# A change to a kernel

A Trainium2 kernel in Tile. Each change is traced through the code before it is run; then its result is given, and at the end why.

## The inputs

From the reference program:

~~~python
D_MODEL = 1024
BATCH = 1
SEQ = 1024
DEPTH = 2
GRID_W = 64
Q_BLOCK = 128
HEAD_DIM = 64
EPS = 1e-6
ROPE_THETA = 10000.0
A_HEADS = 8
A_KV_HEADS = 2
A_GROUPS = A_HEADS // A_KV_HEADS
A_Q = A_HEADS * HEAD_DIM
A_KV = A_KV_HEADS * HEAD_DIM
A_OUT = A_Q
B_HEADS = 8
B_NOPE = 64
B_ROPE = 32
B_V = 64
B_Q_LORA = 256
B_KV_LORA = 128
B_OUT = B_HEADS * B_V
C_HEADS = 16
C_KV_HEADS = 4
C_GROUPS = C_HEADS // C_KV_HEADS
C_Q = C_HEADS * HEAD_DIM
C_KV = C_KV_HEADS * HEAD_DIM
WINDOW = 128
EVEN_IN = A_Q + 2 * A_KV + A_OUT + B_Q_LORA + B_KV_LORA + B_ROPE + B_OUT
EVEN_MIX = A_OUT + B_OUT
ODD_IN = C_Q + 2 * C_KV + C_Q
ODD_MIX = C_Q
N_EVEN = (DEPTH + 1) // 2
N_ODD = DEPTH // 2
kernel_name = "hybrid_gqa_mla_swa_adaln_encoder"
_drawn_inputs = setup_inputs
def setup_inputs(seed: int = 0) -> dict:
    key = jax.random.key(seed)
    ks = jax.random.split(key, 20)
    f32 = jnp.float32
    nrm = lambda k, shape, s: jax.random.normal(k, shape, f32) * s
    gain = lambda k, shape: 1.0 + 0.02 * jax.random.normal(k, shape, f32)
    return {
        "x": nrm(ks[0], (BATCH, SEQ, D_MODEL), 1.0),
        "c": nrm(ks[1], (BATCH, D_MODEL), 1.0),
        "norm_w": gain(ks[2], (DEPTH, D_MODEL)),
        "ada_w": nrm(ks[3], (DEPTH, D_MODEL, 3 * D_MODEL), 0.02),
        "ada_b": nrm(ks[4], (DEPTH, 3 * D_MODEL), 0.02),
        "even_w_in": nrm(ks[5], (N_EVEN, D_MODEL, EVEN_IN), D_MODEL ** -0.5),
        "a_q_norm": gain(ks[6], (N_EVEN, HEAD_DIM)),
        "a_k_norm": gain(ks[7], (N_EVEN, HEAD_DIM)),
        "b_q_lora_norm": gain(ks[8], (N_EVEN, B_Q_LORA)),
        "b_kv_lora_norm": gain(ks[9], (N_EVEN, B_KV_LORA)),
        "b_w_uq": nrm(ks[10], (N_EVEN, B_Q_LORA, B_HEADS * (B_NOPE + B_ROPE)), B_Q_LORA ** -0.5),
        "b_w_uk": nrm(ks[11], (N_EVEN, B_KV_LORA, B_HEADS, B_NOPE), B_KV_LORA ** -0.5),
        "b_w_uv": nrm(ks[12], (N_EVEN, B_KV_LORA, B_HEADS, B_V), B_KV_LORA ** -0.5),
        "even_w_out": nrm(ks[13], (N_EVEN, EVEN_MIX, D_MODEL), EVEN_MIX ** -0.5),
        "odd_w_in": nrm(ks[14], (N_ODD, D_MODEL, ODD_IN), D_MODEL ** -0.5),
        "c_sink": nrm(ks[15], (N_ODD, C_HEADS), 0.5),
        "odd_w_out": nrm(ks[16], (N_ODD, ODD_MIX, D_MODEL), ODD_MIX ** -0.5),
        "final_norm": gain(ks[17], (D_MODEL,)),
    }
def setup_inputs(seed=0):
    import zlib
    import numpy as np
    out = dict(_drawn_inputs(seed))
    spreads = {}
    factors = {'norm_w': 8.0,
     'ada_b': 4.305,
     'a_q_norm': 8.0,
     'a_k_norm': 8.0,
     'b_q_lora_norm': 8.0,
     'b_kv_lora_norm': 8.0,
     'b_w_uq': 3.52,
     'b_w_uk': 3.677,
     'c_sink': 8.0,
     'final_norm': 2.876}
    for name, (base, spread) in spreads.items():
        noise = np.random.default_rng([zlib.crc32(name.encode()), seed]).standard_normal(out[name].shape)
        drawn = base * np.exp(spread * noise) if base else spread * noise
        out[name] = __import__('jax').numpy.asarray(drawn.astype(out[name].dtype))
    for name, factor in factors.items():
        out[name] = (out[name] * factor).astype(out[name].dtype)
    return out
~~~

## The kernel

This version passes the check below. Parts that the changes do not touch are left out, as marked.

~~~python
import heapq
from contextlib import ExitStack, contextmanager
import numpy as np
import concourse.bass as bass
import concourse.tile as tile
from concourse import mybir
from concourse.masks import make_identity
from concourse._compat import with_exitstack
F32 = mybir.dt.float32
F32R = mybir.dt.float32r
AF = mybir.ActivationFunctionType
ALU = mybir.AluOpType
AX = mybir.AxisListType
PSUM = bass.MemoryType.PSUM
DRAM = bass.MemoryType.DRAM
P = 128
D = 1024
T = 1024
NT = T // P
KC = D // P
HD = 64
EPS = 1e-6
BSCALE = 96.0 ** -0.5
FAR = 1e30
C_NW, C_BSH, C_BSC, C_BG, C_QLG, C_KVG, C_FN, C_C = 0, 16, 32, 48, 64, 66, 67, 75
# ... lines 26 to 48 left out
C2_EARLY = 4
W2_ENG = ("act", "dve")
WS_AT = {3: ((0, 0),), 4: ((0, 1),), 5: ((0, 2),), 6: ((0, 3),), 7: ((0, 4),), 8: ((0, 5),), 9: ((1, 0),), 10: ((1, 1),), 11: ((1, 2),), 12: ((1, 3),), 13: ((1, 4),), 14: ((1, 5),)}
WS_SHIFT = 0
LO_POOL = ((0, 0, 1, 0, 1), (0, 0, 0, 0, 0))
T_POOL = (((0, 0), (0, 0), (1, 1), (1, 1)), ((0, 0), (0, 0), (1, 1), (1, 1)))
L0_AT = (("b603"), ("b613"), ("b703"), ("b711"))
B_AT = (14, 13, 14, 15, 15, 15, 19, 19, 22, 23, 27, 27, 23)
PRIO = {"red": 0, "exp": 0, "hi": 0, "lo": 0, "fin": 0, "hi1": 0, "lo1": 0}
# ... lines 58 to 69 stand in the diff
F_FIRST = ((0, "12"), (1, "12"), (0, "3"), (1, "3"), (0, "6745"), (1, "6745"))
F_ORDER = "1627543"
F_BLOCK = {"1": ("A", 0, 0), "2": ("A", 0, 1), "4": ("A", 1, 1), "5": ("S", 1), "6": ("S", 2), "7": ("S", 3), "3": ("S", 4)}
F_CHUNKS = ((0, 3), (3, 6), (6, 9))
F_EARLY = 10
FS_AT = tuple((14 + k, k // 6, k % 6) for k in range(18))
def ft_of(f):
    return dict(k=0, q=2, g=10, G=10)[f[0]] + f[1]
SLOPES = [float(np.float32(2.0) ** np.float32(-8.0 * k / 16)) for k in range(1, 17)]
POW = [2.0 ** -((k + 1) // 2) for k in range(1, 17)]
class VP:
# ... lines 81 to 88 left out
    def rearrange(self, *a, **kw):
        return VP(self.rec, self.key, self.chain + (("rearrange", a, kw),))
    def unsqueeze(self, *a):
        return VP(self.rec, self.key, self.chain + (("unsqueeze", a, {}),))
    def broadcast_to(self, *a):
        return VP(self.rec, self.key, self.chain + (("broadcast_to", a, {}),))
# ... lines 95 to 102 left out
class Recorder:
# ... lines 104 to 106 left out
    def __init__(self, nc, tc, psum, caps, window=400, reserve=None):
# ... lines 108 to 112 left out
        R = self
# ... lines 114 to 122 left out
        before = self.base, self.shift
# ... lines 124 to 133 left out
    def tile(self, pool, shape, dt, name, tag):
        t = pool.tile(shape, dt, name=name, tag=tag)
        self.tag_of[t.tensor.name] = (tag, 1)
        return t
# ... lines 138 to 165 left out
        o.i, o.eng, o.after = len(self.ops), eng, self.after_now if eng == "PE" else None
# ... lines 167 to 170 left out
        for v, wr, name, reg, n, parts, ap in regs:
# ... lines 172 to 197 left out
        ps = any(isinstance(r[0], VP) for r in regs)
# ... lines 199 to 228 left out
    def run(self):
# ... lines 230 to 352 left out
        while started < N or ev:
            for e in engs:
# ... lines 355 to 359 left out
                while h:
                    pr, i = heapq.heappop(h)
# ... lines 362 to 372 left out
                    if e == "SP" or (o.call[0].__name__ == "dma_start"):
# ... lines 374 to 377 left out
                        src = o.call[2].get("in_")
# ... lines 379 to 441 left out
    def moved(self, seq, moves):
        for kind, i, j in moves:
# ... lines 444 to 447 left out
            group, todo = {i}, [i]
# ... lines 449 to 461 left out
        left, seen, before = {}, set(), dict(self.bank_of)
# ... lines 463 to 502 left out
    def peaks(self, tag="u", top=12):
# ... lines 504 to 509 left out
        ev = sorted([(i, 0, t) for t, i in first.items()] + [(i, 1, t) for t, i in last.items()])
        n, out = 0, []
        for i, k, t in ev:
            if k == 0:
                n += self.tag_of[t][1] if tag == bass.MemoryType.PSUM else 1
                out.append((n, i, t))
            else:
                n -= self.tag_of[t][1] if tag == bass.MemoryType.PSUM else 1
# ... lines 518 to 524 stand in the diff
    const = ctx.enter_context(tc.tile_pool(name="const", bufs=1))
    smp = ctx.enter_context(tc.tile_pool(name="smp", bufs=SM_BUFS))
    uap = ctx.enter_context(tc.tile_pool(name="uap", bufs=UA_BUFS))
    up = ctx.enter_context(tc.tile_pool(name="up", bufs=U_BUFS))
    dr = ctx.enter_context(tc.tile_pool(name="dr", bufs=1, space=DRAM))
    psp = ctx.enter_context(tc.tile_pool(name="psp", bufs=1, space=PSUM))
    psum = psp.tile([P, 4096], F32, name="psum")
    ident = const.tile([P, P], F32, name="ident")
    make_identity(tc.nc, ident)
# ... lines 534 to 538 left out
    def U(name, dt=F32):
        return rec.tile(up, [P, 1024], dt, name, "u")
    def UR(name):
        return U(name, F32R)
    def ST(name):
        return U(name)
    def SM(name):
        return rec.tile(smp, [P, 16], F32, name, "sm")
    def UA(name, p=P):
        return rec.tile(uap, [p, 512], F32, name, "ua")
    def PA(name):
        return rec.bank(1, name)
    PV = PT = PA
    def PS(name):
        return rec.bank(2, name)
    def behind(ins, mark):
        ins.after = mark
        return ins
    @contextmanager
    def issue_after(mark):
        before = rec.after_now
# ... lines 560 to 562 left out
    def load(o, i, mark=None):
        return behind(nc.sync.dma_start(out=o, in_=i), mark)
    def f(ap):
        return ap.bitcast(F32)
    def hi_pool(o, i, s=1.0):
        nc.gpsimd.tensor_scalar(o, i, s, 0.0, op0=ALU.mult, op1=ALU.add)
    def sub(o, a, b):
        nc.vector.tensor_tensor(out=o, in0=a, in1=b, op=ALU.subtract)
    def mm3(ps, L, R, start, stop, **kw):
        first = mm(ps, lhsT=L[0], rhs=R[0], start=start, stop=False, **kw)
        mm(ps, lhsT=L[0], rhs=R[1], start=False, stop=False, **kw)
        mm(ps, lhsT=L[1], rhs=R[0], start=False, stop=stop, **kw)
        return first
# ... lines 576 to 582 left out
    def rstd_of(ss, n, width):
        v = SM("v")
        nc.gpsimd.tensor_scalar(v[:, :width], ss, 1.0 / n, EPS, op0=ALU.mult, op1=ALU.add)
        r = SM("r")
        nc.gpsimd.tensor_tensor(out=r[:, :width], in0=v[:, :width], in1=mhalf[:, :width], op=ALU.pow)
        return r
    def transposes(outs, ins, last):
        order = [last] + [j for j in range(len(ins)) if j != last] if last is not None else range(len(ins))
        m_ = None
        for j in order:
            with issue_after(m_):
                t_ = nc.tensor.transpose(out=outs(j), in_=ins[j], identity=ident)
            if last is not None:
                m_ = m_ or t_
# ... lines 597 to 605 left out
        pt = PT(f"cb{j}")
# ... lines 607 to 619 left out
    def warm(n, mark):
        pt = PT(f"warm{mark.i}")
        with rec.at(shift=5000), issue_after(mark):
            for _ in range(n):
                nc.tensor.transpose(out=pt[:, 0:P], in_=ident, identity=ident)
    if WARM[0]:
        warm(WARM[0], rec.ops[-2])
    def ada_sum(o, src, scale, first, name, mark, late=None):
        s = U(name)
        load(s, src, mark)
        behind(nc.vector.tensor_tensor_reduce(out=s, in0=s, in1=cb, scale=scale, scalar=first, op0=ALU.mult,
                                              op1=ALU.add, accum_out=o), late)
    def ada_mods(l, kc, mark=None, late=None):
        k = 8 * l + kc
        for j in range(2):
            scale, first = (0.5, cols[:, C_BSH + k:C_BSH + k + 1]) if j else (nwh[:, k:k + 1], a0[:, k:k + 1])
            ada_sum(mods[:, 2 * k + j:2 * k + j + 1], ada_t[l * 24 + 8 * (1 - j) + kc], scale, first, f"ada{l}{kc}{j}",
                    mark, late)
    def ada_gate(l, b, mark=None):
        for t in range(4 * b, 4 * b + 4):
            k = 8 * l + t
            ada_sum(gcol[:, k:k + 1], ada_t[l * 24 + 16 + t], 0.25, g0[:, k:k + 1], f"adag{l}{t}", mark)
    def A_col(l, kc):
        return mods[:, 16 * l + 2 * kc:16 * l + 2 * kc + 1]
    def sh_col(l, kc):
        return mods[:, 16 * l + 2 * kc + 1:16 * l + 2 * kc + 2]
    def add_squares(acc, src, first, name, eng):
        if first:
            nc.scalar.activation(acc, src, AF.Square)
            return
# ... lines 650 to 656 stand in the diff
        for k, acc in enumerate(accs):
            pt = PA(f"st{name}")
            for j in range(nt):
                m_ = nc.tensor.transpose(out=pt[:, j * P:(j + 1) * P], in_=acc[:, j * P:(j + 1) * P], identity=ident)
            ss = SM("ss")
# ... lines 662 to 670 stand in the diff
            warm(WARM[1], m_)
        r = SM("r")
        marks["rstd", name] = nc.gpsimd.tensor_tensor(out=r[:, 0:nt], in0=v, in1=mhalf[:, 0:nt], op=ALU.pow)
        prs = [PA(f"rb{name}{k}") for k in range(2 if twice else 1)]
        for pr in prs:
            for j in range(nt):
                m_ = nc.tensor.transpose(out=pr[:, j * P:(j + 1) * P], in_=r[:, j:j + 1].broadcast_to([P, P]),
                                         identity=ident)
        if name == "x0" and WARM[2]:
            warm(WARM[2], m_)
        return [pr[:, 0:n] for pr in prs] if twice else pr[:, 0:n]
    def rows_copy(pr, name):
        rb = U(f"rb{name}")[:, 0:pr.proto().shape[1]]
        nc.scalar.copy(rb, pr)
        return rb
    def modulate(l, kc, src, rb, hl, way, keep=None):
        h, lo = hl
        if way == "normed":
            nc.scalar.activation(h, src, AF.Identity, bias=sh_col(l, kc), scale=A_col(l, kc))
            nc.scalar.activation(src, src, AF.Identity, bias=sh_col(l, kc), scale=A_col(l, kc))
            sub(lo, src, f(h))
        elif way == "pool":
            nc.gpsimd.tensor_tensor(out=src, in0=src, in1=rb, op=ALU.mult)
            nc.scalar.activation(h, src, AF.Identity, bias=sh_col(l, kc), scale=A_col(l, kc))
            nc.gpsimd.tensor_scalar(src, src, A_col(l, kc), sh_col(l, kc), op0=ALU.mult, op1=ALU.add)
            sub(lo, src, f(h))
        else:
            if way == "psum":
                t = PA(f"md{l}{kc}")
                nc.vector.scalar_tensor_tensor(out=t, in0=src, scalar=A_col(l, kc), in1=rb, op0=ALU.mult, op1=ALU.mult)
                src = t
            else:
                nc.vector.scalar_tensor_tensor(out=src, in0=src, scalar=A_col(l, kc), in1=rb, op0=ALU.mult,
                                               op1=ALU.mult)
            nc.scalar.activation(h, src, AF.Identity, bias=sh_col(l, kc))
            nc.vector.scalar_tensor_tensor(out=lo, in0=src, scalar=sh_col(l, kc), in1=f(h), op0=ALU.add, op1=ALU.subtract)
            if keep is not None:
                nc.scalar.activation(keep, src, AF.Identity, bias=sh_col(l, kc))
    def wload(ws, ncol, name, hi_eng="pool", mark=None, lo_eng="dve"):
        res = []
        for j, w in enumerate(ws):
            n = w.shape[-1]
            s = U(f"{name}s{j}")
            load(s[:, :n], w, mark)
            h, l = UR(f"{name}h{j}"), UR(f"{name}l{j}")
            if hi_eng == "pool":
                hi_pool(h[:, :n], s[:, :n])
            else:
                nc.scalar.copy(h[:, :n], s[:, :n])
            if lo_eng == "pool":
                nc.gpsimd.tensor_tensor(out=l[:, :n], in0=s[:, :n], in1=f(h[:, :n]), op=ALU.subtract)
            else:
                sub(l[:, :n], s[:, :n], f(h[:, :n]))
            for k in range(n // ncol):
                res.append((h[:, k * ncol:(k + 1) * ncol], l[:, k * ncol:(k + 1) * ncol]))
        return res
    def alloc_hT(l, half):
        H = [UR(f"hT{l}{half}h{k}") for k in range(4)]
        L = [UR(f"hT{l}{half}l{k}") for k in range(4)]
        return [(H[k // 2][:, (k % 2) * 512:(k % 2 + 1) * 512], L[k // 2][:, (k % 2) * 512:(k % 2 + 1) * 512])
                for k in range(KC)]
    def hslice(hT, kc, i):
        h, l = hT[i // 4][kc]
        o = (i % 4) * P
        return h[:, o:o + P], l[:, o:o + P]
    xT = {}
    marks = {}
    def chunk(t, kc):
        return t[kc // 2][:, (kc % 2) * 512:(kc % 2 + 1) * 512]
    def xT_half(half):
# ... lines 741 to 752 left out
        else:
            eng = nc.vector if SQ_ENG[0] == "dve" else nc.gpsimd
            for k2 in range(4):
                load(xT[half][k2], xt[half, k2])
                add_squares(acc, xT[half][k2], k2 == 0, f"sq{half}{k2}", eng)
            eng.tensor_tensor(out=acc[:, 0:512], in0=acc[:, 0:512], in1=acc[:, 512:1024], op=ALU.add)
        return rstd_rows([acc[:, 0:512]], f"x{half}")
    hT0 = [alloc_hT(0, 0), alloc_hT(0, 1)]
# ... lines 761 to 764 left out
    c1 = {}
    def c1_part(i, w, kcs):
        if i not in c1:
            c1[i] = PA(f"c1_{i}")
        for kc in kcs:
            m_ = mm3(c1[i][:, :416], hslice(hT0, kc, i), w[kc - kcs[0]], kc == 0, kc == KC - 1)
            if kc == kcs[0]:
                marks["c1", i, kc // 4] = m_
    def c1_end(i):
        ps = c1[i]
        v3 = ps[:, 128:256].rearrange("p (g d) -> p g d", g=2)
        hi = VA[i // 4][:, i % 4, :, 0, :]
        nc.scalar.copy(karaw[:, i, :], ps[:, 0:128])
        nc.scalar.copy(ckvraw[:, i, :], ps[:, 256:384])
        nc.scalar.copy(krraw[:, i * 32:(i + 1) * 32], ps[:, 384:416])
        nc.scalar.copy(hi, v3)
        sub(VA[i // 4][:, i % 4, :, 1, :], v3, f(hi))
    qz = [U(f"qz{p}").rearrange("p (t c) -> p t c", t=8) for p in range(4)]
    c3 = {}
    def c3_part(i, w, kcs):
        if i not in c3:
            c3[i] = PA(f"c3_{i}")
        for kc in kcs:
            m_ = mm3(c3[i], hslice(hT0, kc, i), w[kc - kcs[0]], kc == 0, kc == KC - 1)
            if kc == 0:
                marks["c3", i] = m_
        return m_
# ... lines 792 to 817 stand in the diff
            if b < 0:
                for kc in (-2 - 2 * b, -1 - 2 * b):
                    ada_mods(l, kc, m0)
            else:
                ada_gate(l, b, m0)
    ada_place = [tuple(a) if isinstance(a, (tuple, list)) else a for a in ADA_AT]
    def ada_at(place, m0):
        for step, a in enumerate(GS_AT):
            if a == place:
                gate_sums(step, m0)
        for n, a in enumerate(ada_place):
            if a == place:
                ada_fill(n, m0)
# ... lines 831 to 833 left out
    for kc in range(KC):
        ada_mods(0, kc, late=marks["rstd", "x0"])
        c = chunk(xT[0], kc)
        nc.vector.tensor_tensor(out=c, in0=c, in1=rb0 if kc else rp0, op=ALU.mult)
        if kc % 2 == 0:
            w1 += wload([w_c1[kc // 2]], 416, f"w1{kc // 2}", hi_eng=START_ENG[0], lo_eng=START_ENG[1])
            w3 += wload([w_c3[kc // 2]], 512, f"w3{kc // 2}", hi_eng=START_ENG[2], lo_eng=START_ENG[3])
        modulate(0, kc, chunk(xT[0], kc), None, hT0[0][kc], "normed")
        if kc == 0:
            rb0 = rows_copy(rp0, "x0")
        for i in range(E1):
# ... lines 845 to 856 stand in the diff
    for half in range(2):
        for k2 in range(4):
            nc.sync.dma_start(out=h_sp[half, k2], in_=xT[half][k2])
    rows_g = const.tile([P, 144], F32, name="rows_g")
    nc.sync.dma_start(out=rows_g, in_=rows_d[:, 0:144].partition_broadcast(P)[:, 0])
    tabs = ST("tabs")
    nc.sync.dma_start(out=tabs, in_=tabs_d[:, 0:1024])
    relt = const.tile([P, 768], F32, name="relt")
    load(relt, tabs_d[:, 1536:2304])
# ... lines 866 to 869 left out
    def gain_tables(r0, name):
# ... lines 871 to 873 left out
        nc.gpsimd.tensor_tensor(out=tc_, in0=CCv, in1=g.unsqueeze(1).broadcast_to([P, 8, 64]), op=ALU.mult)
        ts_ = t[:, 512:1024].rearrange("p (t b s e) -> p t b s e", t=8, b=2, s=2)
        gv = g.rearrange("p (b s e) -> p b s e", b=2, s=2)
        for s in range(2):
            nc.gpsimd.tensor_tensor(out=ts_[:, :, :, s, :], in0=SSv[:, :, :, s, :],
                                    in1=gv[:, :, 1 - s, :].unsqueeze(1).broadcast_to([P, 8, 2, 16]), op=ALU.mult)
# ... lines 880 to 882 left out
    def norm_rope_a(x, tab, name, half, eng):
        w = U(f"nr{name}{half}")
        h4 = slice(4 * half, 4 * half + 4)
# ... lines 886 to 888 left out
        nc.scalar.activation(t1_, x, AF.Square)
        ss = SM(f"ss{name}")
        nc.vector.tensor_reduce(out=ss[:, 0:8].rearrange("p (t g) -> p t g", t=4),
                                in_=t1_.rearrange("p t (g d) -> p t g d", g=2), axis=AX.X, op=ALU.add)
        r = rstd_of(ss[:, 0:8], HD, 8)
        x4 = x.rearrange("p t (g d) -> p t g d", g=2)
        eng.tensor_tensor(out=x4, in0=x4, op=ALU.mult, in1=r[:, 0:8].rearrange("p (t g) -> p t g", t=4)
                          .unsqueeze(3).broadcast_to([P, 4, 2, 64]))
# ... lines 897 to 905 left out
    khh = [UR(f"khh{g}") for g in range(2)]
    kll = [UR(f"kll{g}") for g in range(2)]
    def k_stack_a(half):
        norm_rope_a(karaw, ktab, "k", half, nc.vector)
        pt = PT(f"kaT{half}")
        for j in range(4):
            nc.tensor.transpose(out=pt[:, j * P:(j + 1) * P], in_=karaw[:, half * 4 + j, :], identity=ident)
        c = slice(half * 512, half * 512 + 512)
        for g in range(2):
            r = slice(g * 64, g * 64 + 64)
            q = slice(64 - g * 64, 128 - g * 64)
            nc.scalar.copy(khh[g][r, c], pt[r, :])
            nc.scalar.copy(khh[g][q, c], pt[r, :])
        for g in range(2):
            r = slice(g * 64, g * 64 + 64)
            q = slice(64 - g * 64, 128 - g * 64)
            sub(kll[g][r, c], pt[r, :], f(khh[g][r, c]))
            sub(kll[g][q, c], pt[r, :], f(khh[g][q, c]))
    k_stack_a(0)
    norm_rope_a(qz[0], qtab, "q0", 0, nc.vector)
    with issue_after(m_):
# ... lines 927 to 935 stand in the diff
        ada_at(("c1", i), marks["c1", i, 0])
    for i in range(4, NT):
        c3_part(i, w3, range(KC))
        c3_end(i)
        ada_at(("c3", i), marks["c3", i])
    kr_sp = dr.tile([P, 256], F32, name="kr_sp")
    nc.sync.dma_start(out=kr_sp, in_=krraw[:, 0:256])
    k_stack_a(1)
    norm_rope_a(qz[0], qtab, "q0", 1, nc.vector)
# ... lines 945 to 953 stand in the diff
        w = U("latw")
        wv = w.rearrange("p (t c) -> p t c", t=8)
        nc.scalar.activation(wv, ckvraw, AF.Square)
        ss = SM("sskv")
        nc.vector.tensor_reduce(out=ss[:, 0:8], in_=wv, axis=AX.X, op=ALU.add)
        r = rstd_of(ss[:, 0:8], 128, 8)
        nc.vector.tensor_tensor(out=ckvraw, in0=ckvraw, in1=r[:, 0:8].unsqueeze(2).broadcast_to([P, 8, 128]),
                                op=ALU.mult)
        ckvT = U("ckvT")
        for half in range(2):
            pt = PT(f"ckvTp{half}")
# ... lines 965 to 987 stand in the diff
        nc.vector.scalar_tensor_tensor(out=o, in0=o, scalar=sign, in1=ps, op0=ALU.add, op1=ALU.mult)
# ... lines 989 to 996 stand in the diff
        return [(H[k // 2][:, (k % 2) * 512:(k % 2 + 1) * 512], L[k // 2][:, (k % 2) * 512:(k % 2 + 1) * 512])
                for k in range(4)]
    def combine(b11, b21, b12, b22, name, engs):
        nv, ng = nc.vector, nc.gpsimd
        E = lambda c: ng if c == "p" else nv
        for eng, o, a, b in ((engs[0], b22, b12, b22), (engs[1], b12, b12, b11), (engs[2], b11, b11, b22),
                             (engs[3], b21, b21, b11)):
            for j in range(2):
                E(eng).tensor_tensor(out=o[j], in0=a[j], in1=b[j], op=ALU.subtract)
        T = {}
        for n, o, eng in (("6", b11, engs[4]), ("7", b22, engs[5]), ("4", b21, engs[6]), ("5", b12, engs[7])):
            H, L = two(f"{name}{n}h"), two(f"{name}{n}l")
            for j in range(2):
                nc.scalar.copy(H[j], o[j])
# ... lines 1011 to 1017 stand in the diff
        if 2 * d >= len(g_stream) or d in g_doubles:
            return
        s = U(f"wg{d}s")
        todo = g_stream[2 * d:2 * d + 2]
        blocks_ = []
# ... lines 1023 to 1043 stand in the diff
            d[n // 2] = U(f"{name}{n // 2}")
        return d[n // 2][:, (n % 2) * 512:(n % 2) * 512 + 512]
    def g_step(at=None):
        k = g_step.k
        g_step.k += 1
        n, p = g_stream[k]
        fa, fb = G_PAIRS[n]
        h, l = g_doubles[k // 2]
        W = [[t[:, (k % 2) * 512 + kc * P:(k % 2) * 512 + (kc + 1) * P] for t in (h, l)] for kc in range(4)]
        bank = n, {"1": "X", "2": "X", "3": "K", "6": "Y", "7": "Y", "4": "Y", "5": "Z"}[p]
        first = bank not in gbank
        if first:
            gbank[bank] = PA(f"g{n}{bank[1]}")
        ps = gbank[bank]
        for kc in range(4):
            with issue_after(at):
                m_ = mm3(ps, W[kc], gTT[p][kc], first and kc == 0, kc == 3, skip_group_check=True)
            if kc == 0:
                m0 = m_
        t0 = keep_of(gk0, n, "gk0")
# ... lines 1064 to 1070 stand in the diff
            t1 = keep_of(gk1, n, "gk1")
            nc.vector.tensor_tensor(out=ps, in0=ps, in1=t0, op=ALU.subtract)
            nc.vector.tensor_tensor(out=t1, in0=t1, in1=ps, op=ALU.subtract)
# ... lines 1074 to 1102 stand in the diff
        S = PS(f"S{name}")
        first = None
        for b in range(2):
            m_ = qk(S[:, b * 512:(b + 1) * 512], b)
            first = first or m_
        marks[name] = first
        nm = SM("nm")
        with rec.at(shift=PRIO["red"]):
            nc.vector.tensor_reduce(out=nm[:, 0:1], in_=S, axis=AX.X, op=ALU.max, negate=True)
        pt = U(f"P{name}")
        sm = SM("sm")
        with rec.at(shift=PRIO["exp"]):
            nc.scalar.activation(pt, S, AF.Exp, bias=nm[:, 0:1], accum_out=sm[:, 0:1])
        r = SM("rs")
# ... lines 1117 to 1119 left out
    def pv_step(Ps, V, acc, kt, name):
        pt = PT(f"T{name}{kt}")
        transposes(lambda j: pt[:, j * P:(j + 1) * P], [Ps[j][:, kt * P:(kt + 1) * P] for j in range(4)], T_LAST)
        hl = UR(f"hl{name}{kt}")
        with rec.at(shift=PRIO["hi"]):
            nc.scalar.copy(hl[:, 0:512], pt)
        with rec.at(shift=PRIO["lo"]):
            sub(hl[:, 512:1024], pt, f(hl[:, 0:512]))
        mm(acc, lhsT=V, rhs=hl[:, 0:512], start=(kt == 0), stop=False)
        return mm(acc, lhsT=V, rhs=hl[:, 512:1024], start=False, stop=(kt == NT - 1))
    def pv_final(acc, og, gate, h, half):
        r = slice((h % 2) * 64, (h % 2) * 64 + 64)
        c = slice(half * 512, half * 512 + 512)
        tmp = UA(f"ot{h}{half}", 64)
        nc.scalar.copy(tmp, acc[64:128, :])
# ... lines 1135 to 1163 left out
    def q_stack_a(p, mark=None):
# ... lines 1165 to 1174 left out
        for half in range(2):
# ... lines 1176 to 1204 left out
    for h in range(8):
        for half in range(2):
            g = h // 4
            def qk_of(j, h=h, half=half, g=g):
                def qk(ps, b):
                    i = half * 4 + j
                    q = Qa[h][:, i * P:(i + 1) * P]
                    m_ = mm(ps, lhsT=q, rhs=khh[g][:, b * 512:(b + 1) * 512], start=True, stop=False)
# ... lines 1213 to 1215 left out
            groupsA.append(dict(
                name=f"a{h}{half}", h=h, half=half, qk=qk_of,
                V=lambda kt, g=g: VA[kt // 4][:, kt % 4, g, :, :].rearrange("p s d -> p (s d)"),
                og=lambda p=h // 2: og_get(("0", p)), gate=lambda p=h // 2: gT["0", p],
                done=(lambda p=h // 2: og_done(("0", p), p)) if h % 2 and half else (lambda: None)))
    B = {}
    def b_start(mark):
# ... lines 1223 to 1233 left out
        ckvT, cqT = lat[0], lat[1:]
# ... lines 1235 to 1264 left out
        for half in range(2):
# ... lines 1266 to 1276 left out
    def b_qrope():
        CTv, STv = rope["C"], rope["S"]
        zs = [U(f"qrz{j}").rearrange("p (t c) -> p t c", t=4) for j in range(2)]
        for i in range(NT):
            ps = PA(f"qr{i}")
            for k in range(2):
                w = [a[:, 512:768] for a in B["uq"][k]]
                L = [a[:, i * P:(i + 1) * P] for a in B["cq"][k]]
# ... lines 1285 to 1297 left out
        for hb in range(2):
            h, l = U(f"qrh{hb}"), U(f"qrl{hb}")
            for half in range(2):
                pt = PT(f"qrT{hb}{half}")
                for j in range(4):
                    nc.tensor.transpose(out=pt[:, j * P:(j + 1) * P], in_=zs[half][:, j, hb * P:(hb + 1) * P],
                                        identity=ident)
# ... lines 1305 to 1310 left out
    def b_values(hb):
        for k2 in range(4):
            VB[hb, k2] = UR(f"VB{hb}{k2}").rearrange("p (t h s d) -> p t h s d", t=2, h=4, s=2)
        for kt in range(NT):
            ps = PA(f"vb{hb}{kt}")
            L = [a[:, kt * P:(kt + 1) * P] for a in B["ckv"]]
            R = [a[:, 512 + hb * 256:512 + hb * 256 + 256] for a in B["ukv"]]
# ... lines 1318 to 1322 left out
    q1, q2, k2 = {}, {}, {}
# ... lines 1324 to 1328 left out
    def b_heads(p, half):
# ... lines 1330 to 1335 left out
        ps = PA(f"kn{p}{half}")
        L = [a[:, p * P:(p + 1) * P] for a in B["ukv"]]
        R = [a[:, c] for a in B["ckv"]]
# ... lines 1339 to 1345 left out
        ps = PA(f"qn{p}{half}")
        for k in range(2):
            L = [a[:, p * P:(p + 1) * P] for a in B["uq"][k]]
            R = [a[:, c] for a in B["cq"][k]]
# ... lines 1350 to 1356 left out
    for h in range(8):
        for half in range(2):
            def qk_of(j, h=h, half=half):
                def qk(ps, b):
                    i = slice((half * 4 + j) * P, (half * 4 + j + 1) * P)
                    s = slice(b * 512, (b + 1) * 512)
                    m_ = mm(ps, lhsT=q1[h][:, i], rhs=B["k1"][h % 3][:, s], start=True, stop=False)
# ... lines 1364 to 1367 left out
            groupsB.append(dict(
                name=f"b{h}{half}", h=h, half=half, qk=qk_of,
                V=lambda kt, h=h: VB[h // 4, kt // 2][:, kt % 2, h % 4, :, :].rearrange("p s d -> p (s d)"),
# ... lines 1371 to 1380 left out
    def weight_sums(l, step, mark):
        for j in range(2):
            S = lambda a: ws_sp[l, a, j]
            A = lambda r, c: w_out[l][r - 1, 2 * (c - 1) + j]
# ... lines 1385 to 1393 left out
    def feature_sums(c, step, mark):
        c0, c1 = F_CHUNKS[c]
        S = lambda a: fs_sp[a, c]
        A = lambda r, k: w_f1[r - 1, k - 1][:, c0 * 512:c1 * 512]
        for add, o, i in [((0, S(1), A(2, 1)), (0, S(3), A(1, 1))), ((1, S(1), A(2, 2)),),
                          ((0, S(2), S(1)), (1, S(3), A(2, 1))), ((1, S(2), A(1, 1)),),
                          ((0, S(4), S(2)),), ((1, S(4), A(1, 2)),)][step]:
# ... lines 1401 to 1404 left out
    def before(n):
        m0 = mark_of(n - 1)
        for at, c, step in FS_AT:
            if at == n:
                feature_sums(c, step, mark_of(n - 1))
        for l, step in WS_AT.get(n, ()):
            with rec.at(shift=WS_SHIFT):
                weight_sums(l, step, mark_of(n - 1))
        with issue_after(m0), rec.at(shift=PREP_SHIFT if n else 0):
# ... lines 1414 to 1434 left out
    def y_of(l, half, res, ft, c0=0, n=512):
# ... lines 1436 to 1441 left out
    def layer1_after():
        accs = {}
        fn = lambda f_: cols[:, C_FN + f_:C_FN + f_ + 1]
        def finish(res, half, c0, n, pr, last):
            if last:
                pr, p2 = pr
# ... lines 1448 to 1486 left out
    def wino_out(l, w, kept, at, res_src, after):
# ... lines 1488 to 1513 left out
        def split(ts, name, sign=1, lo_eng=None):
# ... lines 1515 to 1530 left out
        def product(ps, A, B, u, first, c0=0, n=512):
            for k in range(4):
                m_ = mm3(ps[:, c0:c0 + n], [a[:, u * P:(u + 1) * P] for a in A[k]], [b[:, c0:c0 + n] for b in B[k]],
                         first and k == 0, k == 3, skip_group_check=True)
                if k == 0:
                    m0 = m_
            return m0
        def add_y(half, ft, ps, sign, c0=0, n=512):
# ... lines 1539 to 1541 left out
        def phase(name, A, B, banks, first, reads, c0=0, n=512):
# ... lines 1543 to 1548 left out
        def quarter(name, mark):
            ts = []
            for j in range(2):
                t = tile2(f"{name}{l}{j}")
                n_ = int(name[1:])
# ... lines 1554 to 1565 left out
        for half in range(2):
# ... lines 1567 to 1614 left out
        for c0, n in blocks:
# ... lines 1616 to 1620 left out
    def layer0_after():
        accs = {}
# ... lines 1623 to 1651 left out
        ps = PA(f"v1_{i}")
        for kc in range(KC):
# ... lines 1654 to 1662 left out
    def combined():
# ... lines 1664 to 1668 left out
        T = {}
        for name, o, eng in (("6", b11, nv), ("7", b22, nv), ("4", b21, ng), ("5", b12, nv)):
            H, L = two(f"T{name}h"), two(f"T{name}l")
# ... lines 1672 to 1680 left out
    def f_load(d, mark):
        if 2 * d >= len(stream) or d in doubles:
            return
        todo = stream[2 * d:2 * d + 2]
        w = 512 * len(todo)
        s = U(f"wf{d}s")
        for e, (n, p) in enumerate(todo):
            kind, *at = F_BLOCK[p]
            if kind == "A":
                src = w_f1[at[0], at[1]][:, n * 512:(n + 1) * 512]
            else:
                c, (c0, _) = [(c, r) for c, r in enumerate(F_CHUNKS) if r[0] <= n < r[1]][0]
                src = fs_sp[at[0], c][:, (n - c0) * 512:(n - c0 + 1) * 512]
# ... lines 1694 to 1702 left out
    def f_step():
# ... lines 1704 to 1708 left out
        W = [[t[:, (k % 2) * 512 + kc * P:(k % 2) * 512 + (kc + 1) * P] for t in (h, l)] for kc in range(4)]
# ... lines 1710 to 1713 left out
        ps = fbank[bank]
        for kc in range(4):
            m_ = mm3(ps, W[kc], TT[p][kc], first and kc == 0, kc == 3, skip_group_check=True)
            if kc == 0:
                m0 = m_
# ... lines 1719 to 1806 left out
    def win_S(g, i):
# ... lines 1808 to 1812 left out
        for a in range(2):
            for b in range(2):
# ... lines 1815 to 1817 left out
                m_ = mm(s, lhsT=q, rhs=kh1[g][:, lo * P:(lo + n) * P], start=True, stop=False)
# ... lines 1819 to 1822 left out
                nc.vector.tensor_tensor_reduce(out=pt, in0=s, in1=relt[:, b * 384 + o:b * 384 + o + n * P],
                                               scale=POW[4 * g + j], scalar=sinkn[:, j + 4 * g:j + 4 * g + 1], op0=ALU.add,
# ... lines 1825 to 1838 left out
    def win_PV(g, i, Ps, lo, n, og):
        acc = PV(f"pv1_{g}{i}")
        for t in range(n):
# ... lines 1842 to 1850 left out
            V = V1[kt // 2][:, kt % 2, g].rearrange("p s d -> p (s d)")
            mm(acc, lhsT=V, rhs=hl[:, 0:512], start=(t == 0), stop=False)
            m_ = mm(acc, lhsT=V, rhs=hl[:, 512:1024], start=False, stop=(t == n - 1))
# ... lines 1854 to 1868 left out
    TT = {"1": hT1[0][0:4], "2": hT1[0][4:8]}
# ... lines 1870 to 1873 left out
    TT = combined()
# ... lines 1875 to 1880 left out
    m_ = None
    prev = None
    for g in range(4):
        og1[g] = [U(f"og1{g}{half}") for half in range(2)]
        for i in range(NT):
            m0 = m_
            if prev is not None:
                m_ = win_PV(*prev)
# ... lines 1889 to 1896 left out
    for half in range(2):
# ... lines 1898 to 1903 left out
def _rope(pos, dim):
    inv = np.float32(10000.0) ** (-np.arange(0, dim, 2, dtype=np.float32) / np.float32(dim))
    ang = pos.astype(np.float32)[:, None] * inv.astype(np.float32)[None, :]
    return np.cos(ang).astype(np.float32), np.sin(ang).astype(np.float32)
def _tables():
    t = np.arange(T)
# ... lines 1910 to 1912 left out
    lay = lambda a: np.ascontiguousarray(a.reshape(NT, P, -1).transpose(1, 0, 2)).reshape(P, -1)
    CC = lay(np.concatenate([cr, cr, cc, cc], 1))
    SS = lay(np.concatenate([-sr, sr, -sc, sc], 1))
    CT = lay(np.concatenate([ct, ct], 1))
    STt = lay(np.concatenate([-st, st], 1))
    rel = np.abs(np.arange(384)[None, :] - 128 - np.arange(P)[:, None]).astype(np.float32)
    rel[rel > 128] = FAR
    rel = [(r / np.float32(s)).astype(np.float32) for r, s in ((rel * np.float32(SLOPES[0]), 0.5), (rel, 1.0))]
    return np.ascontiguousarray(np.concatenate([CC, SS, CT, STt] + rel, 1).astype(np.float32))
def _layout(i):
    i = {k: np.asarray(v) for k, v in i.items()}
    col = lambda v: np.ascontiguousarray(v.reshape(-1, P).T)
    ab = i["ada_b"]
    cols = np.concatenate([col(i["norm_w"][0]), col(i["norm_w"][1]), col(ab[0, 0:1024]), col(ab[1, 0:1024]),
# ... lines 1927 to 1929 left out
    rows = np.concatenate([i["a_q_norm"][0], i["a_k_norm"][0], i["c_sink"][0]])[None]
    uq = i["b_w_uq"][0].reshape(256, 8, 96)
    uq = np.concatenate([uq[:, :, :64].reshape(256, 512), uq[:, :, 64:].reshape(256, 256)], 1)
    def chunks(w, per):
        n = w.shape[1]
        return np.ascontiguousarray(w.reshape(-1, per, P, n).transpose(0, 2, 1, 3)).reshape(-1, P, per * n)
    def fts(w):
        return np.concatenate([chunks(w[:, c:c + P], 8) for c in range(0, w.shape[1], P)])
    def pairs(w, fts_):
        half = lambda r, c: np.concatenate([w[p[r]][:, c * 512:(c + 1) * 512] for p in fts_], 1)
        return np.ascontiguousarray(np.stack([np.stack([half(r, c) for c in range(2)]) for r in range(2)]))
    ada_t = np.ascontiguousarray(i["ada_w"].transpose(0, 2, 1)).reshape(48, P, 1024)
    w0, w1 = i["even_w_in"][0], i["odd_w_in"][0]
# ... lines 1943 to 1950 stand in the diff
                w_f1=pairs(fts(np.concatenate([w1[:, 1024:1280], w1[:, 0:1024], w1[:, 1536:2560]], 1)),
                           [[ft_of(f_) for f_ in p] for p in F_PAIRS]),
                w_out1=half(i["odd_w_out"][0]), cols_d=cols, rows_d=rows, tabs_d=_tables())
def _tokens(o):
    o = np.asarray(o).reshape(2, 4, P, 1024)
    last = o[1].reshape(4, P, 2, 2, 256).transpose(0, 1, 3, 2, 4).reshape(4, P, 1024)
    o = np.stack([o[0], last]).reshape(2, 4, P, 2, 512)
    return np.ascontiguousarray(o.transpose(0, 4, 1, 3, 2)).reshape(1, T, D)
def kernel(**inputs):
# ... lines 1960 to 1963 left out
    for name, a in _layout(inputs).items():
        a = np.ascontiguousarray(a)
# ... lines 1966 to 1968 left out
    with tile.TileContext(nc, schedule_with_timeline_sim=True) as tc:
        encoder_kernel(tc, out=out, **args)
    r = run_bass_kernel_spmd(nc, [arrays], core_ids=[0])
    return _tokens(r.results[0]["out_0"])
~~~

## The check

Each version is built for the chip and then run in the instruction-level simulator with its race detector on. The run must end, and the outputs must be finite and agree with the reference within bounds. A version can fail by a data race, a semaphore race, a deadlock, NaN or inf, wrong values, a read of memory that it has not written, or a refusal by the build. The simulator fills memory that was never written with NaN and refuses most reads of bytes that still belong to an earlier tile. Tile gives a tile its slot at its first write; tiles of one tag take their slots in the order in which the code first writes them, while other ready work may be reordered; a deadlock over slots is found when the kernel is built. The race detector takes semaphore waits and drains, with what follows from them, as order. Queue order serves between TensorE's matmuls and transposes, except in the row-tile case below; on another engine it does not order a compute instruction's write after an earlier compute instruction's read, whatever the distance. It also counts as data races, when nothing orders them, two engines on one PSUM bank and 32-partition quadrant, reads included; two matmuls from different row tiles of one tiling mode into one bank and quadrant; and two Pool instructions in which different Q7 cores both read or both write the same 16 partitions, the cores being counted from each operand's start partition. A wait on an engine's compute instruction covers its earlier compute instructions. Most reads of SBUF or PSUM bytes last written under another tensor's name are refused, padding included.

## Change 1, to the kernel above

~~~diff
--- before.py
+++ after.py
@@ -58,12 +58,16 @@
 T_LAST = None
 T1_LAST = 3
 START_ENG = ("act", "dve", "act", "dve")
-ADA_AT = (("c3", 4), ("c3", 7), 17, 19, 21, 23, ("op", 0, 4), ("op", 1, 0))
-GS_AT = (("c1", 4), ("c1", 6), ("c3", 4), ("c3", 6), ("c2", 4), ("c2", 5))
-G_PAIRS = ((0, 4), (1, 5), (2, 6), (3, 7))
+ADA_AT = (("c3", 4), ("c3", 7), 17, 20, 23, 26, ("op", 0, 4), ("op", 1, 0))
+GS_AT = (("s", 0), ("s", 1), ("c1", 4), ("c1", 6), ("c3", 4), ("c3", 5))
+G_PAIRS = ((0, 4), (1, 5), (2, 6), (3, 7), (8, 9))
+G_LATE = (0, 1, 4, 2, 3)
 G_ORDER = "6745"
-G_ENG = "vvvpvvpv"
-G_AT = tuple(12 + min(16, 4 + n) for n in range(16))
+G_ENG = "vvvvvvvv"
+HF_AT = (4, 8)
+G_HI = "pool"
+G_LO = "pool"
+G_AT = (19, 20, 21, 22, 24, 25, 26, 27, 29, 30, 31, 32, 34, 35, 35, 35)
 MOVES = ()
 F_PAIRS = ((("k", 0), ("q", 0)), (("q", 1), ("q", 2)), (("q", 3), ("q", 4)), (("q", 5), ("g", 0)), (("k", 1), ("g", 1)),
            (("q", 6), ("q", 7)), (("g", 2), ("g", 3)), (("g", 4), ("g", 5)), (("G", 6), ("G", 7)))
@@ -518,7 +522,7 @@
         best = max(out)
         return best, [(m, i, t) for m, i, t in out if m >= best[0] - 3][:top]
 @with_exitstack
-def encoder_kernel(ctx: ExitStack, tc: tile.TileContext, xt, ada_t, w_c1, w_c2, w_c3, w_g0, w_uq, w_ukv, w_out0, w_v1,
+def encoder_kernel(ctx: ExitStack, tc: tile.TileContext, xt, ada_t, w_c1, w_c3, w_g0, w_uq, w_ukv, w_out0, w_v1,
                    w_f1, w_out1, cols_d, rows_d, tabs_d, out, dump=None):
     if dump is None:
         dump = lambda name, ap: None
@@ -650,7 +654,7 @@
         t = U(name)[:, 0:src.shape[1]]
         nc.scalar.activation(t, src, AF.Square)
         eng.tensor_tensor(out=acc, in0=acc, in1=t, op=ALU.add)
-    def rstd_rows(accs, name, twice=False):
+    def rstd_rows(accs, name, twice=False, n_=D):
         n = accs[0].shape[1]
         nt = n // P
         v = None
@@ -662,9 +666,9 @@
             nc.vector.tensor_reduce(out=ss[:, 0:nt], in_=pt[:, 0:n].rearrange("p (t c) -> p t c", t=nt), axis=AX.X,
                                     op=ALU.add)
             if k == 0:
-                nc.vector.tensor_scalar(ss[:, 4:4 + nt], ss[:, 0:nt], 1.0 / D, EPS, op0=ALU.mult, op1=ALU.add)
+                nc.vector.tensor_scalar(ss[:, 4:4 + nt], ss[:, 0:nt], 1.0 / n_, EPS, op0=ALU.mult, op1=ALU.add)
             else:
-                nc.vector.scalar_tensor_tensor(out=ss[:, 4:4 + nt], in0=ss[:, 0:nt], scalar=1.0 / D, in1=v, op0=ALU.mult,
+                nc.vector.scalar_tensor_tensor(out=ss[:, 4:4 + nt], in0=ss[:, 0:nt], scalar=1.0 / n_, in1=v, op0=ALU.mult,
                                                op1=ALU.add)
             v = ss[:, 4:4 + nt]
         if name == "x0" and WARM[1]:
@@ -792,26 +796,20 @@
     def c3_end(i):
         for p in range(4):
             nc.scalar.copy(qz[p][:, i, :], c3[i][:, p * P:(p + 1) * P])
-    cqraw = [U(f"cqraw{j}").rearrange("p (t c) -> p t c", t=4) for j in range(2)]
-    def c2_tile(i):
-        ps = PA(f"c2_{i}")
-        for kc in range(KC):
-            m_ = mm3(ps[:, :256], hslice(hT0, kc, i), w2[kc], kc == 0, kc == KC - 1)
-            if kc == 0:
-                marks["c2", i] = m_
-        nc.scalar.copy(cqraw[i // 4][:, i % 4, :], ps[:, :256])
     blocks = [(0, 0), (0, 1), (1, -1), (1, -2), (1, -3), (1, -4), (1, 0), (1, 1)]
-    gs_sp = {a: dr.tile([P, 2064], F32, name=f"gs{a}")[:, 0:2048] for a in range(1, 5)}
+    gs_sp = {a: dr.tile([P, 2576], F32, name=f"gs{a}")[:, 0:2560] for a in range(1, 5)}
     def gate_sums(step, mark):
         A = lambda r, k: w_g0[r - 1, k - 1]
         S = gs_sp
+        parts = ((0, 1024), (1024, 2560))
         for add, o, i in [((0, S[1], A(2, 1)), (0, S[3], A(1, 1))), ((1, S[1], A(2, 2)),),
                           ((0, S[2], S[1]), (1, S[3], A(2, 1))), ((1, S[2], A(1, 1)),),
                           ((0, S[4], S[2]),), ((1, S[4], A(1, 2)),)][step]:
-            if add:
-                behind(nc.gpsimd.dma_start(out=o, in_=i, accum_op=ALU.add), mark)
-            else:
-                load(o, i, mark)
+            for c0, c1_ in parts:
+                if add:
+                    behind(nc.gpsimd.dma_start(out=o[:, c0:c1_], in_=i[:, c0:c1_], accum_op=ALU.add), mark)
+                else:
+                    load(o[:, c0:c1_], i[:, c0:c1_], mark)
     def ada_fill(n, m0):
         l, b = blocks[n]
         with rec.at(shift=ADA_SHIFT), issue_after(m0):
@@ -845,12 +843,14 @@
             c1_part(i, w1[kc:], [kc])
         for i in range(E3):
             m_ = c3_part(i, w3[kc:], [kc])
-    w2 = wload([w_c2[j] for j in range(2)], 256, "w2", hi_eng=W2_ENG[0], lo_eng=W2_ENG[1])
     for i in range(E1):
         c1_end(i)
     for i in range(E3):
         c3_end(i)
     rb0 = rows_copy(xT_half(1), "x1")
+    for step, a_ in enumerate(GS_AT):
+        if a_[0] == "s":
+            gate_sums(step, m_)
     for kc in range(KC):
         modulate(0, kc, chunk(xT[1], kc), rb0, hT0[1][kc], MOD_WAY[0][kc % len(MOD_WAY[0])], chunk(xT[1], kc))
     h_sp = dr.tile([2, 4, P, 1024], F32, name="h_sp")
@@ -927,9 +927,6 @@
         for i in range(E3, 4):
             c3_part(i, w3, range(KC))
             c3_end(i)
-        for i in range(C2_EARLY):
-            c2_tile(i)
-            ada_at(("c2", i), marks["c2", i])
     for i in range(E1, NT):
         c1_part(i, w1, range(KC))
         c1_end(i)
@@ -945,9 +942,6 @@
     q_sp = dr.tile([3, P, 1024], F32, name="q_sp")
     for p in range(1, 4):
         nc.sync.dma_start(out=q_sp[p - 1], in_=qz[p].rearrange("p t c -> p (t c)"))
-    for i in range(C2_EARLY, NT):
-        c2_tile(i)
-        ada_at(("c2", i), marks["c2", i])
     qlg = SM("qlg")
     nc.vector.tensor_scalar_mul(qlg[:, 0:2], cols[:, C_QLG:C_QLG + 2], BSCALE)
     def latents():
@@ -965,23 +959,21 @@
             for j in range(4):
                 nc.tensor.transpose(out=pt[:, j * P:(j + 1) * P], in_=ckvraw[:, half * 4 + j, :], identity=ident)
             nc.vector.tensor_scalar_mul(ckvT[:, half * 512:(half + 1) * 512], pt, cols[:, C_KVG:C_KVG + 1])
-        cqT = [U(f"cqT{k}") for k in range(2)]
-        for j in range(2):
-            w = U(f"cqw{j}")
-            wv = w.rearrange("p (t c) -> p t c", t=4)
-            nc.scalar.activation(wv, cqraw[j], AF.Square)
-            ss = SM("sscq")
-            nc.vector.tensor_reduce(out=ss[:, 0:4], in_=wv, axis=AX.X, op=ALU.add)
-            r = rstd_of(ss[:, 0:4], 256, 4)
-            nc.vector.tensor_tensor(out=cqraw[j], in0=cqraw[j], in1=r[:, 0:4].unsqueeze(2).broadcast_to([P, 4, 256]),
-                                    op=ALU.mult)
+        return ckvT
+    cqT = []
+    def cq_norm():
+        for half in range(2):
+            c = slice(half * 512, half * 512 + 512)
+            w = U(f"cqw{half}")
             for k in range(2):
-                pt = PT(f"cqTp{j}{k}")
-                for t in range(4):
-                    nc.tensor.transpose(out=pt[:, t * P:(t + 1) * P], in_=cqraw[j][:, t, k * P:(k + 1) * P],
-                                        identity=ident)
-                nc.vector.tensor_scalar_mul(cqT[k][:, j * 512:(j + 1) * 512], pt, qlg[:, k:k + 1])
-        return [ckvT] + cqT
+                nc.scalar.activation(w[:, k * 512:(k + 1) * 512], cqT[k][:, c], AF.Square)
+            nc.gpsimd.tensor_tensor(out=w[:, 0:512], in0=w[:, 0:512], in1=w[:, 512:1024], op=ALU.add)
+            pr = rstd_rows([w[:, 0:512]], f"cq{half}", n_=256)
+            for k in range(2):
+                nc.vector.scalar_tensor_tensor(out=cqT[k][:, c], in0=cqT[k][:, c], scalar=qlg[:, k:k + 1], in1=pr,
+                                               op0=ALU.mult, op1=ALU.mult)
+        for k in range(2):
+            nc.sync.dma_start(out=lat_sp[1 + k], in_=cqT[k])
     gT = {}
     def gated(o, ps, sign):
         nc.scalar.activation(o, ps, AF.Tanh, scale=0.5)
@@ -989,8 +981,7 @@
     lat_sp = [dr.tile([P, 1024], F32, name=f"lat_sp{j}") for j in range(3)]
     gate_sp = [dr.tile([P, 1024], F32, name=f"gate_sp{j}") for j in range(4)]
     with rec.at(shift=LAT_SHIFT):
-        for j, t in enumerate(latents()):
-            nc.sync.dma_start(out=lat_sp[j], in_=t)
+        nc.sync.dma_start(out=lat_sp[0], in_=latents())
     def two(name):
         return [UR(f"{name}{j}") for j in range(2)]
     def halves(H, L):
@@ -1011,7 +1002,7 @@
                 E(eng).tensor_tensor(out=L[j], in0=o[j], in1=f(H[j]), op=ALU.subtract)
             T[n] = halves(H, L)
         return T
-    g_stream = [(n, p) for p in "123" for n in range(4)] + [(n, p) for n in range(4) for p in G_ORDER]
+    g_stream = [(n, p) for n in range(5) for p in "123"] + [(n, p) for n in G_LATE for p in G_ORDER]
     g_doubles, gbank, gk0, gk1 = {}, {}, {}, {}
     gTT = {"1": hT0[0][0:4], "2": hT0[0][4:8], "3": hT0[1][4:8]}
     def g_load(d, mark):
@@ -1023,21 +1014,34 @@
         for e, (n, p) in enumerate(todo):
             kind, *at = F_BLOCK[p]
             blocks_.append(((w_g0[at[0], at[1]] if kind == "A" else gs_sp[at[0]]), n))
-        if todo[0][1] == todo[1][1] and todo[1][0] == todo[0][0] + 1:
-            load(s, blocks_[0][0][:, todo[0][0] * 512:todo[0][0] * 512 + 1024], mark)
+        for e, (src, n) in enumerate(blocks_):
+            load(s[:, e * 512:(e + 1) * 512], src[:, n * 512:(n + 1) * 512], mark)
+        s = s[:, 0:512 * len(todo)]
+        h, l = (t[:, 0:512 * len(todo)] for t in (UR(f"wg{d}h"), UR(f"wg{d}l")))
+        if G_HI == "act":
+            nc.scalar.copy(h, s)
         else:
-            for e, (src, n) in enumerate(blocks_):
-                load(s[:, e * 512:(e + 1) * 512], src[:, n * 512:(n + 1) * 512], mark)
-        h, l = UR(f"wg{d}h"), UR(f"wg{d}l")
-        hi_pool(h, s)
-        nc.gpsimd.tensor_tensor(out=l, in0=s, in1=f(h), op=ALU.subtract)
+            hi_pool(h, s)
+        if G_LO == "dve":
+            sub(l, s, f(h))
+        else:
+            nc.gpsimd.tensor_tensor(out=l, in0=s, in1=f(h), op=ALU.subtract)
         g_doubles[d] = h, l
     def g_tile(ft):
         if ("0", ft) not in gT:
             gT["0", ft] = U(f"gT{ft}")
         return gT["0", ft]
+    def g_end(n, e, half, ps, sign):
+        ft = G_PAIRS[n][e]
+        c = slice(half * 512, half * 512 + 512)
+        if ft < 8:
+            gated(g_tile(ft)[:, c], ps, sign)
+            return
+        if not cqT:
+            cqT.extend(U(f"cqT{k}") for k in range(2))
+        nc.scalar.activation(cqT[e][:, c], ps, AF.Copy, scale=sign)
     def g_out(ft):
-        if ft >= 4:
+        if ft > 3:
             nc.sync.dma_start(out=gate_sp[ft - 4], in_=gT["0", ft])
     def keep_of(d, n, name):
         if n // 2 not in d:
@@ -1064,7 +1068,7 @@
         if p == "1":
             nc.scalar.copy(t0, ps)
         elif p == "2":
-            gated(g_tile(fa)[:, 0:512], ps, 1.0)
+            g_end(n, 0, 0, ps, 1.0)
         elif p == "3":
             nc.scalar.copy(keep_of(gk1, n, "gk1"), ps)
         elif p == "6":
@@ -1074,29 +1078,35 @@
         elif p == "7":
             nc.scalar.copy(t0, ps)
         elif p == "4":
-            gated(g_tile(fb)[:, 0:512], ps, 1.0)
+            g_end(n, 1, 0, ps, 1.0)
         elif p == "5":
             t1 = keep_of(gk1, n, "gk1")
             t = PA(f"g{n}W")
             nc.vector.tensor_tensor(out=t, in0=ps, in1=t0, op=ALU.add)
-            gated(g_tile(fb)[:, 512:1024], t, 1.0)
+            g_end(n, 1, 1, t, 1.0)
             nc.vector.tensor_tensor(out=ps, in0=ps, in1=t1, op=ALU.subtract)
-            gated(g_tile(fa)[:, 512:1024], ps, -1.0)
-            for ft in (fa, fb):
-                g_out(ft)
+            g_end(n, 0, 1, ps, -1.0)
+            if fa < 8:
+                g_out(fb)
+            else:
+                cq_norm()
         if k % 2 == 0:
             g_load(k // 2 + 2, m0)
         marks["g", k] = m0
         return m0
     g_step.k = 0
     for d in range(2):
-        g_load(d, marks["c2", 5 + d])
+        g_load(d, marks["c3", 4 + d])
     hf0 = {}
-    for half, k2 in ((1, 0), (1, 1), (1, 2), (1, 3), (0, 0), (0, 1), (0, 2), (0, 3)):
+    def hf_load(half, k2, mark):
         hf0[half, k2] = U(f"hf{half}{k2}")
-        load(hf0[half, k2], h_sp[half, k2], marks["c2", 5])
-    for k in range(12):
-        g_step()
+        load(hf0[half, k2], h_sp[half, k2], mark)
+    for k in range(15):
+        m0 = g_step()
+        if k in HF_AT:
+            half = 1 - HF_AT.index(k)
+            for k2 in range(4):
+                hf_load(half, k2, m0)
     H_ = lambda half, a: [hf0[half, 2 * a], hf0[half, 2 * a + 1]]
     gTT.update(combine(H_(0, 0), H_(0, 1), H_(1, 0), H_(1, 1), "G", G_ENG))
     def softmax_unit(qk, name):
@@ -1943,8 +1953,7 @@
     half = lambda w: np.stack([chunks(w[:, b:b + 512], 2) for b in (0, 512)])
     xt = np.ascontiguousarray(i["x"][0].T.reshape(4, 2, P, 2, 512).transpose(3, 0, 2, 1, 4)).reshape(2, 4, P, 1024)
     return dict(xt=xt, ada_t=ada_t,
-                w_c1=chunks(np.concatenate([w0[:, 512:768], w0[:, 1536:1696]], 1), 2), w_c2=chunks(w0[:, 1280:1536], 4),
-                w_c3=chunks(w0[:, 0:512], 2), w_g0=pairs(fts(np.concatenate([w0[:, 768:1280], w0[:, 1696:2208]], 1)), G_PAIRS),
+                w_c1=chunks(np.concatenate([w0[:, 512:768], w0[:, 1536:1696]], 1), 2), w_c3=chunks(w0[:, 0:512], 2), w_g0=pairs(fts(np.concatenate([w0[:, 768:1280], w0[:, 1696:2208], w0[:, 1280:1536]], 1)), G_PAIRS),
                 w_uq=chunks(uq, 1),
                 w_ukv=np.concatenate([i["b_w_uk"][0].reshape(128, 512), i["b_w_uv"][0].reshape(128, 512)], 1),
                 w_out0=half(i["even_w_out"][0]), w_v1=chunks(w1[:, 1280:1536], 4),
~~~

### Trace

1. Hunks in order.
   - Constants: `ADA_AT` and `GS_AT` get new places. `G_PAIRS` gains (8, 9). `G_LATE`, `HF_AT`, `G_HI` and `G_LO` are new. `G_ENG` is all DVE and `G_AT` has new numbers.
   - Signature: `w_c2` is dropped.
   - `rstd_rows`: divisor `n_`.
   - `cqraw`, `c2_tile`, the `w2` load and both c2 loops go. `gs_sp` grows to 2576 wide, 2560 used. `gate_sums` issues two column parts.
   - Gate sums with place "s" are issued after `xT_half(1)`.
   - `latents` returns `ckvT` only. `cq_norm` makes cq in transposed form and stores `lat_sp[1 + k]`.
   - `g_stream`: 15 early and 20 late steps. `g_load` handles a short last pair. `g_end` is new. hf loads sit inside the early loop.
   - `_layout`: the cq columns join `w_g0`.

2. Weight shapes. `fts` over 512 + 512 + 256 columns gives 10 tiles of [128, 1024]. `pairs` concatenates five 512-wide halves, so each of the four blocks is [128, 2560]. Slices `n * 512:(n + 1) * 512` end at 2560 for n = 4. Parts (0, 1024) and (1024, 2560) cover all columns. The shapes agree.

3. Are the sums written before they are read? Steps 0 and 1 run at "s", 2 at ("c1", 4), 3 at ("c1", 6), 4 at ("c3", 4), 5 at ("c3", 5). Both loops call `ada_at` with those places: c3 over 4..7, c1 over `range(E1, NT)`, which reached 4 and 6 already. The mark at "s" is `m_` from `c3_part(i, w3[kc:], [kc])`, the same one that the later `with issue_after(m_)` uses. The first S read by a weight load is block "3" = S[4] in `g_load(1)`, traced after all six steps.

4. Accumulating DMAs. The Trainium skill's DMA page warns that an accumulate loses writes landing in between unless the earlier DMA's semaphore is waited for. The two parts touch disjoint columns. S[1]+=A22 follows S[1]=A21 through one DRAM tile, so Tile sees the overlap per part and adds the wait.

5. Marks. `g_load(d, marks["c3", 4 + d])` reads ("c3", 4) and ("c3", 5), set at `if kc == 0` in `c3_part`. Printed uses of `marks["c2", ...]` are all removed. Left-out lines cannot be checked for one.

6. Stream by hand. k = 0, 1, 2 are (0,"1"), (0,"2"), (0,"3"); k = 7 is (2,"2"); k = 14 is (4,"3"). Pair d = 7 holds (4,"3") and (0,"6"); d = 17 holds only (3,"5"), and `s`, `h`, `l` are cut to 512. k = 34 asks `g_load(19)`: 38 >= 35 returns. Each step's pair was loaded before it, from k = 2 on at least two steps earlier. Banks X for n now live over two consecutive steps, where formerly four X banks were open together, so early PSUM use falls.

7. Keep tiles. `keep_of` uses n // 2, so n = 4 uses only columns 0:512 of a third tile in each of gk0 and gk1. "1" writes t0, "6" reads it, "7" rewrites it, "5" reads it. Late order does not mix halves of a shared tile.

8. cq values. "2" writes cqT[0][:, 0:512], "4" writes cqT[1][:, 0:512], "5" writes cqT[1][:, 512:] with +1 and cqT[0][:, 512:] with -1. For a gate with sign -1 the code makes (tanh(ps/2) - 1) * ps, which for ps = -z is (tanh(z/2) + 1) * z; so the bank holds -z and scale -1 recovers z. The Copy activation reads PSUM and writes SBUF with an immediate scale, legal on ScalarE. All four quarters exist before `cq_norm()`.

9. `cq_norm`. Squares go to w, and the Pool add runs in SBUF on [128, 512], the same partitions. `rstd_rows` transposes four 128-blocks, reduces over features and divides by 256. EPS joins after the division, as in `rstd_of(..., 256, 4)`. `pr` is [128, 512], with a token's rstd on every row. The final DVE op has in0 in SBUF and in1 in PSUM: one PSUM tensor, all at partition 0. `qlg` holds norm gain times BSCALE and is written once, before. It now occupies one "sm" slot until step 27; slots come from a free pool, so this costs one slot and no overwrite.

10. Does `G_AT` have too few entries? There are 20 late steps and 16 entries. The old list ran 16, 17, ..., 28, with 12 + 16 = 28 = old stream length. Read as cumulative targets per A group, the new list ends at 35, the new stream length, so the count is consistent. The consuming line is left out.

11. Gates in time? Under that reading n = 0 ends at step 19 (group 0), n = 1 at 23 (group 4: 24), cq at 27 (group 7), n = 2 at 31 (group 10), n = 3 at 35 (group 13). Group 9 is h = 4, half = 1, and reads columns 512:1024 of gT2, written at step 31. Its own target is 30. If `pv_final` of group 9 is traced before `before(10)`, those bytes are unwritten. `pv_step` needs all four Ps of a group, and the layer 1 loop runs `win_PV(*prev)` one iteration late. A one-group lag in layer 0 makes 31 at group 10 exactly enough only if the steps of group 10 are traced before that `pv_final`. The loop is left out, so this remains open. For p = 3, group 13 has 35, in time.

12. cq to its reader. `lat_sp[1]` and `lat_sp[2]` are stored at step 27, group 7; the smallest `B_AT` is 13. The DRAM tiles carry the dependency if `b_start` loads after that place.

13. hf loads. k = 4 loads half 1 and k = 8 half 0, from h_sp stored earlier. All eight exist before `combine`.

14. Slots of "u". Against the old code at `combine`: gk tiles 6 for 4, plus cqT 2, so about four more. In exchange, the w2 tiles, cqraw and the early hf residence go. At k = 10..12 hT0 still holds 12 tiles, since the new order uses "1", "2", "3" for every n; hf 8, gk 4, gT 4 and the weight pairs stand beside them. Steps 12 and 13 free hT0[0] without needing later tiles. `U_BUFS` is left out, so the total cannot be formed and no cycle shows.

15. Weighing. Printed arithmetic, shapes, signs and dependencies hold. Ranked risks: the half of gT2 at group 9, then slots of "u". The riskiest new access is the `pr` read in `cq_norm`, closed by the Tile-tracked PSUM tile and the step order that ends n = 4 with "5". The forecast is a pass, with the unseen loop as main doubt.

Verdict before the run: it passes the check (chance of passing: 66 in 100).

### Result

The version read memory that it had not written, or went out of bounds.

~~~text
RuntimeError: Attempt to read data for sbuf tensor gT2_261 (id: 175) accessed memory that's potentially conflicting with
  - wg1l_239 (line 139, id: 153)
~~~

## Trying a fix

Step 11 found it. `gT2` has its slot from step 7's columns 0:512, and the other half still holds `wg1l`. Group 9 needs count 31 but `G_AT[9]` is 30. A repair must reach 31 by entry 8, the margin that the old list kept.

~~~diff
--- before.py
+++ after.py
@@ -68,5 +68,5 @@
 G_HI = "pool"
 G_LO = "pool"
-G_AT = (19, 20, 21, 22, 24, 25, 26, 27, 29, 30, 31, 32, 34, 35, 35, 35)
+G_AT = (19, 20, 21, 22, 24, 25, 27, 29, 31, 32, 33, 34, 35, 35, 35, 35)
 MOVES = ()
 F_PAIRS = ((("k", 0), ("q", 0)), (("q", 1), ("q", 2)), (("q", 3), ("q", 4)), (("q", 5), ("g", 0)), (("k", 1), ("g", 1)),
~~~

Pair 2 now ends at entry 8, and pair 3 at entry 12, each one group before its second half is read. No target falls and no late group after the first gains more than two steps, as entries 4, 8 and 12 already did. The step order is kept, so tiles are mostly released sooner. Denser steps could still exhaust PSUM banks or "u" slots in the unprinted loop, and a later fault may have been hidden. A pass is likelier. Chance of passing: 77 in 100.

The patched version passed the check.

The run confirms that pair 2 had to end sooner; the patched version was not run on a chip. The patch cures the fault. "A repair must reach 31 by entry 8" is too strong: on the tries' own reading of `G_AT`, a guess at the left-out consuming line, entry 9 suffices. No run tested entry 12 alone. Given up is the slower pace before entry 8: entries 6 and 7 now add two steps each, where they added one. `G_LATE` with 2 before 4 was another place.

## Why change 1 failed

The rule is the check's: most reads of bytes last written under another tensor's name are refused, this one among them, and the first write of one half gives a tile its slot without filling the other. Before the change each pair was complete at the first group of its first head, 24 steps at index 8 for pair 2. A chip would likely be harmed too (not run): Tile orders a write traced later behind the read, so stale weight bytes would be used as the gate.

The trace in hindsight. Step 11 found the exact place, then left it open by leaning on a one-group lag borrowed from the layer 1 loop, `win_PV(*prev)`, which says nothing about layer 0. Step 15 kept this as its first risk and still forecast a pass.

A comparison with the replaced list would have weighed against that. The old list, 12 + min(16, 4 + n), gives 16, 20, 24 and 28 at groups 0, 4, 8 and 12, exactly the counts at which pairs 0 to 3 were finished in the old 28-step stream. The new list finishes pair 2 two groups later than that, past the first group that needs half 1. Pair 3 slips to 35 at group 13, still the first group to read its half 1; the patched version brings it back to group 12. The other counts in step 11 recount correctly.

Step 14 miscounts slots, though not the ones that failed: a slot comes at the first write, so at `combine` only cqT[0] (k = 13) holds one, cqT[1] being first written by (4,"4"), k = 25; and step k = 12 itself writes a fifth gk tile.

To carry over. When a change reorders a stream of producing steps and retunes its schedule of cumulative targets, compute for each half-written tile the step that writes the second half and the first group that reads it, and require the target at that group to cover the step, with no assumed lag.
